# A change to a kernel

A Trainium2 kernel in Tile. Each change is traced through the code before it is run; then its result is given, and at the end why.

## The inputs

From the reference program:

~~~python
D_MODEL = 1024
BATCH = 1
SEQ = 256
DEPTH = 2
GRID_W = 64
CTX_LEN = 256
D_FF = 2816
N_MOD = 9
N_BRANCH = 3
FOURIER_GROUPS = 4
FOURIER_CH = 64
RET_HEADS = 6
RET_QK = 32
RET_V = 64
RET_CHUNK = 128
DIFF_HEADS = 6
DIFF_QK = 32
DIFF_V = 64
Q_BLOCK = 128
ROPE_BASE = 10000.0
EPS = 1e-6
F_W = FOURIER_GROUPS * FOURIER_CH
RET_QW = RET_HEADS * RET_QK
RET_VW = RET_HEADS * RET_V
DIFF_QW = DIFF_HEADS * 2 * DIFF_QK
DIFF_VW = DIFF_HEADS * DIFF_V
D_IN = F_W + 2 * RET_QW + 2 * RET_VW + 2 * DIFF_QW + DIFF_VW + N_BRANCH * D_MODEL
kernel_name = "hybrid_fourier_retention_diffattn_dit"
_drawn_inputs = setup_inputs
def setup_inputs(seed: int = 0) -> dict:
    key = jax.random.key(seed)
    ks = jax.random.split(key, 20)
    f32 = jnp.float32
    def nrm(k, shape, scale):
        return jax.random.normal(k, shape, f32) * scale
    base_logit = jnp.log(2.0 ** (5.0 + jnp.arange(RET_HEADS, dtype=f32)) - 1.0)
    return {
        "x": nrm(ks[0], (BATCH, SEQ, D_MODEL), 1.0),
        "c": nrm(ks[1], (BATCH, D_MODEL), 1.0),
        "ctx": nrm(ks[2], (BATCH, CTX_LEN, D_MODEL), 1.0),
        "c_ctx": nrm(ks[3], (D_MODEL,), 1.0),
        "w_ada": nrm(ks[4], (DEPTH, D_MODEL, N_MOD * D_MODEL), 0.5 * D_MODEL ** -0.5),
        "b_ada": nrm(ks[5], (DEPTH, N_MOD * D_MODEL), 0.02),
        "norm_g": 1.0 + nrm(ks[6], (DEPTH, 3, D_MODEL), 0.02),
        "ffn_w1": nrm(ks[7], (DEPTH, 2, D_MODEL, D_FF), D_MODEL ** -0.5),
        "ffn_w3": nrm(ks[8], (DEPTH, 2, D_MODEL, D_FF), D_MODEL ** -0.5),
        "ffn_w2": nrm(ks[9], (DEPTH, 2, D_FF, D_MODEL), D_FF ** -0.5),
        "w_in": nrm(ks[10], (DEPTH, D_MODEL, D_IN), D_MODEL ** -0.5),
        "ret_decay_logit": base_logit + nrm(ks[11], (DEPTH, 2, RET_HEADS), 0.01),
        "diff_lambda": nrm(ks[12], (DEPTH, 4, DIFF_QK), 0.1),
        "diff_subln": 1.0 + nrm(ks[13], (DEPTH, DIFF_V), 0.02),
        "w_branch_f": nrm(ks[14], (DEPTH, F_W, D_MODEL), F_W ** -0.5),
        "w_branch_r": nrm(ks[15], (DEPTH, RET_VW, D_MODEL), RET_VW ** -0.5),
        "w_branch_d": nrm(ks[16], (DEPTH, DIFF_VW, D_MODEL), DIFF_VW ** -0.5),
        "w_out": nrm(ks[17], (DEPTH, D_MODEL, D_MODEL), D_MODEL ** -0.5),
        "final_g": 1.0 + nrm(ks[18], (D_MODEL,), 0.02),
    }
def setup_inputs(seed=0):
    import zlib
    import numpy as np
    out = dict(_drawn_inputs(seed))
    spreads = {}
    factors = {'norm_g': 5.538, 'diff_subln': 26.972, 'final_g': 8.547}
    for name, (base, spread) in spreads.items():
        noise = np.random.default_rng([zlib.crc32(name.encode()), seed]).standard_normal(out[name].shape)
        drawn = base * np.exp(spread * noise) if base else spread * noise
        out[name] = jnp.asarray(drawn.astype(out[name].dtype))
    for name, factor in factors.items():
        out[name] = (out[name] * factor).astype(out[name].dtype)
    return out
~~~

## The kernel

This version passes the check below. Parts that the changes do not touch are left out, as marked.

~~~python
import math
from contextlib import ExitStack, contextmanager
from itertools import zip_longest
import numpy as np
import concourse.bass as bass
import concourse.tile as tile
from concourse import mybir
from concourse._compat import with_exitstack
F32 = mybir.dt.float32
F32R = mybir.dt.float32r
AF = mybir.ActivationFunctionType
ALU = mybir.AluOpType
AX = mybir.AxisListType
P = 128
D = 1024
KD = D // P
L = 256
NTOK = 2 * L
DEPTH = 2
DFF = 2816
KF = DFF // P
NMOD = 9
# ... lines 23 to 28 left out
O_F, O_RQ, O_RK, O_RV, O_RG, O_DQ, O_DK, O_DV, O_GT = 0, 256, 448, 640, 1024, 1408, 1792, 2176, 2560
def _constants():
# ... lines 31 to 56 left out
    for g in range(2):
        s = slice(64 * g, 64 * g + 64)
# ... lines 59 to 61 left out
    th = 2 * np.pi * ((t[:, None] * t[None, :]) % L) / L
    nrm = 1.0 / math.sqrt(L * 64)
    cl = np.stack([np.cos(th) * nrm, -np.sin(th) * nrm], 1)
    out["k_dftl"] = np.ascontiguousarray(cl.reshape(2, P, 2, L).transpose(1, 0, 2, 3)).astype(f32)
    return out
@with_exitstack
def dit_kernel(ctx: ExitStack, tc: tile.TileContext, I: dict, out: bass.AP):
    nc = tc.nc
    v, s, te, gp, sy = nc.vector, nc.scalar, nc.tensor, nc.gpsimd, nc.sync
# ... lines 71 to 80 stand in the diff
    ps = ctx.enter_context(tc.tile_pool(name="ps", bufs=2, space=bass.MemoryType.PSUM))
    def zone(i, dt=F32):
        return tz.tile([P, 3 * D], dt, tag=f"t{i}", name=f"zone{i}")
    def half_zone(i, dt=F32):
        return sp.tile([P, 3 * NTOK], dt, tag=f"v{i}", name=f"half{i}")
    def weight_places(n):
        z = [zone(i, F32R).rearrange("p (a k n) -> p a k n", a=3, k=4) for i in range(2)]
        if n == 2:
            return [(z[0][:, 0], z[0][:, 1]), (z[1][:, 0], z[1][:, 1])]
        return [(z[0][:, i], z[1][:, i]) for i in range(n)]
    def psum(name):
        return ps.tile([P, 2, 512], F32, tag="ps", name=name)
    def psum_bg(name):
        return ps.tile([P, 2, 512], F32, tag="psf", name=name)
# ... lines 95 to 134 left out
    for l in range(DEPTH):
        modT.append(const.tile([P, NMOD, KD, 2], F32, name=f"modT{l}"))
        biasT.append(const.tile([P, NMOD * KD], F32, name=f"biasT{l}"))
    amod = [const.tile([P, 3, KD, 2], F32, name=f"amod{l}") for l in range(DEPTH)]
    gmod = [const.tile([P, 3, KD, 2], F32, name=f"gmod{l}") for l in range(DEPTH)]
# ... lines 140 to 154 left out
    def ada_first(q, c32):
# ... lines 156 to 158 left out
                      xi.tile([P, 2, 2, L], F32, tag="wada", name="wada", bufs=15))
# ... lines 160 to 163 left out
        for k in range(KD):
            for m in range(2):
                for b in range(2):
                    r = 32 * (2 * m + b)
                    te.matmul(pa[r:r + 32, 0, 0:P], c32[:, k, :], ws[k // 2][:, k % 2, m, b * P:(b + 1) * P],
                              start=(k == 0), stop=(k == KD - 1), tile_position=(0, r))
            if k % 2:
                yield
        mrow = qrow
        v.tensor_copy(mrow, pa[:, 0, 0:P])
        te.transpose(pa[:, 1, 0:P], mrow, ident)
        k2 = slice(2 * q, 2 * q + 2)
        v.tensor_tensor(modT[0][:, 0:2, k2], pa[:, 1, 0:P].rearrange("p (m b r) -> p m b r", m=2, b=2)[:, :, :, 0:2],
                        biasT[0][:, 0:16].rearrange("p (m k) -> p m k", m=2)[:, :, k2].unsqueeze(3)
                        .to_broadcast([P, 2, 2, 2]), ALU.add)
# ... lines 179 to 209 stand in the diff
            try:
                next(pending[0])
                n -= 1
            except StopIteration:
                pending.pop(0)
    def weave(main, fill, share):
        due = 0.0
        live = True
        for _ in main:
            due += share
            while live and due >= 1:
                due -= 1
                live = next(fill, "end") != "end"
        for _ in fill:
            pass
    def load_raw(srcs, nk, n):
        raw = wr.tile([P, nk, n], F32, tag="wr", name="wraw")
        o = 0
        for src in srcs:
            wd = src.shape[-1]
            sy.dma_start(raw[:, :, o:o + wd], src)
            o += wd
        return raw
    def split(srcs, nk, n, own=None, eng=v):
        raw = load_raw(srcs, nk, n) if isinstance(srcs, list) else srcs
        if own:
            hi, lo = own[0][:, 0:nk], own[1][:, 0:nk]
        else:
            hi = wh.tile([P, nk, n], F32R, tag="whi", name="whi")
            lo = wh.tile([P, nk, n], F32R, tag="wlo", name="wlo")
        split_act(hi, lo, raw, eng)
        return hi, lo
    def rowsof(w, k0, nk, c0, n):
        return w[k0 * P:(k0 + nk) * P, c0:c0 + n].rearrange("(k p) n -> p k n", p=P)
    def mm3(o, wt, k, c0, x, start, stop):
        hi, lo = wt
        xh, xl = x
        a, b = hi[:, k, c0:c0 + P], lo[:, k, c0:c0 + P]
        te.matmul(o, a, xh, start=start, stop=False)
        te.matmul(o, a, xl, start=False, stop=False)
        te.matmul(o, b, xh, start=False, stop=stop)
    def split_act(hi, lo, src, eng=v):
        s.copy(hi, src)
        eng.tensor_tensor(lo, src, hi.bitcast(F32), ALU.subtract)
# ... lines 254 to 258 left out
    class Stats:
        def __init__(self, name):
            self.name, self.n, self.more = name, [0, 0], []
            self.acc = sm.tile([P, NTOK], F32, tag="acc", name=f"acc_{name}", bufs=1)
        def add(self, k, t, apart=False):
            c = slice(t * L, (t + 1) * L)
            if self.n[t] == 0:
                s.activation(self.acc[:, c], X[0][:, k, c], AF.Square)
            else:
                sq = sm.tile([P, L], F32, tag="sq", name="sq")
                s.activation(sq, X[0][:, k, c], AF.Square)
                if apart:
                    self.more.append(sq)
                else:
                    v.tensor_tensor(self.acc[:, c], self.acc[:, c], sq, ALU.add)
            self.n[t] += 1
        def close(self, t):
            c = slice(t * L, (t + 1) * L)
            assert self.n[t] == KD
            ms = psum_bg(f"ms_{self.name}{t}")[:, 0, 0:L]
            te.matmul(ms, ones, self.acc[:, c], start=True, stop=not self.more)
            for sq in self.more:
                te.matmul(ms, ones, sq, start=False, stop=True)
            tmp = sm.tile([P, L], F32, tag="sq", name="rtmp")
            rsqrt(self.acc[:, c], tmp, ms)
# ... lines 284 to 292 stand in the diff
            c = slice(t * L, (t + 1) * L)
            h = self.raw[t, k] = sm.tile([P, L], F32, tag="h", name="h", bufs=4)
            v.tensor_tensor(h, X[0][:, k, c], st.acc[:, c], ALU.mult)
        def parts(self, tks, quick=False):
            l, n = self.l, self.n
            for t, k in tks:
                h, a, b = self.raw[t, k], amod[l][:, n, k, t:t + 1], modT[l][:, 3 * n, k, t:t + 1]
                if quick:
                    v.tensor_scalar(h, h, a, b, op0=ALU.mult, op1=ALU.add)
                else:
                    s.activation(h, h, AF.Identity, scale=a, bias=b)
            for t, k in tks:
                hi = self.hi[:, k, t * L:(t + 1) * L]
# ... lines 306 to 314 left out
        def done(self):
            with tc.issue_after(self.last_act.ins), tc.issue_after(self.last_dve.ins):
                yield
    class Entry(Norm):
        def __init__(self, name, l, n, nt, weights, accs, early=False):
            super().__init__(name, l, n, nt)
            self.weights, self.gets, self.accs, self.early = weights, accs, [], early
        def prepare(self, pool):
            self.places()
            self.chunks = self.weights()
            if self.early:
                self.xh, self.xl = (pool.tile([P, KD, L + 2], F32R, name=x) for x in ("xh", "xl"))
# ... lines 327 to 333 left out
        def finish(self, st):
            self.cols = sm.tile([P, 2, 2], F32, tag="cols", name="cols", bufs=1)
            for i, acc in enumerate(self.accs):
                v.tensor_copy(self.cols[:, i], acc[:, :, L])
                v.tensor_tensor(X[0][:, 2 * i:2 * i + 2, L:], acc[:, :, 0:L],
                                st.acc[:, 0:L].unsqueeze(1).to_broadcast([P, 2, L]), ALU.mult)
        def gated(self, gt):
            for m in range(2):
                s.activation(gt[:, m], X[0][:, m, L:], AF.Silu, bias=self.cols[:, 0, m:m + 1])
            for m in range(2):
                v.scalar_tensor_tensor(gt[:, m], X[0][:, 2 + m, L:], self.cols[:, 1, m:m + 1], gt[:, m],
                                       op0=ALU.add, op1=ALU.mult)
        def product(self, t, k):
            c = slice(t * L, (t + 1) * L)
            hi, lo = self.hi, self.lo
            if self.early:
                c, hi, lo = slice(0, L + 2), self.xh, self.xl
            if not self.accs:
                self.accs = [get(name) for get, name, _ in self.gets]
            for acc, chunks, (_, _, tiles) in zip(self.accs, self.chunks, self.gets):
                wt, k0, _ = chunks[k // 4]
                for m in range(tiles):
                    mm3(acc[:, m, c], wt, k - k0, m * P, (hi[:, k, c], lo[:, k, c]), k == 0, k == KD - 1)
    class Output:
        def prepare(self, pool):
            self.xg = hp.tile([P, KD, L], F32, tag="hhi", name="xg")
            self.out = hp.tile([P, 2, D], F32, tag="hlo", name="ot")
# ... lines 361 to 391 left out
        eng = mybir.EngineType
        with tc.manual_schedule(engines={eng.PE, eng.DVE, eng.Activation}):
# ... lines 394 to 416 left out
        with tc.manual_schedule(engines={eng.PE, eng.DVE, eng.Activation}):
# ... lines 418 to 436 left out
    def residual(gate, d, t, acc):
        c = slice(t * L, (t + 1) * L)
        v.scalar_tensor_tensor(X[0][:, d, c], acc, gate[:, d, t:t + 1], X[0][:, d, c],
                               op0=ALU.mult, op1=ALU.add)
    def product(acc, chunks, x, nt):
        last = chunks[-1][1] + chunks[-1][2] - 1
        for wt, k0, n in chunks:
            for k in range(n):
                for m in range(2):
                    mm3(acc[:, m, 0:nt], wt, k, m * P, (x[0][:, k0 + k, 0:nt], x[1][:, k0 + k, 0:nt]),
                        k0 + k == 0, k0 + k == last)
    def run(gen):
        for _ in gen:
            pass
    def load(w, kt, c0, r0=0, places=None):
# ... lines 452 to 459 stand in the diff
                accs = {}
                def prod(t, d, a=0, b=KF):
                    c = slice(t * L, (t + 1) * L)
                    if a == 0:
                        accs[t, d] = (psum, psum_bg)[d]("py")[:, 0, 0:L]
                    for wt, k0, n in chunks:
                        for k in range(max(a - k0, 0), min(b - k0, n)):
                            mm3(accs[t, d], wt, k, d * P, (x[0][:, k0 + k, c], x[1][:, k0 + k, c]),
                                k0 + k == 0, k0 + k == kt - 1)
                def res(t, d):
                    residual(gate, 2 * cg + d, t, accs[t, d])
                    st.add(2 * cg + d, t, apart=(nt == L and d == 1))
                handover(prod, res, nt // L, st, entry)
            else:
                acc = psum("py")
                for k in range(0, kt, 4):
                    n = min(4, kt - k)
                    wt = split([rowsof(w, r0 + k, n, cg * 2 * P, 2 * P)], n, 2 * P)
                    for i in range(n):
                        for m in range(2):
                            mm3(acc[:, m, 0:nt], wt, i, m * P, (x[0][:, k + i, 0:nt], x[1][:, k + i, 0:nt]),
                                k + i == 0, k + i == kt - 1)
                    yield
                for t in range(nt // L):
                    for d in range(2):
                        residual(gate, 2 * cg + d, t, acc[:, d, t * L:(t + 1) * L])
                        if st is not None:
                            st.add(2 * cg + d, t)
# ... lines 488 to 493 stand in the diff
            q = [[(x[:, 4 * c:4 * c + 4, 0:L], x[:, 4 * c:4 * c + 4, L:]) for x in (hi, lo)] for c in range(2)]
# ... lines 495 to 634 stand in the diff
        mixer_consts.update(perm=cload("k_perm", [P, 2, P]), rope=cload("k_rope", [P, 4, L]),
                            dist=cload("k_dist", [P, 384]))
    lgs, lams, slns = [], [], []
    def mixer_scalars(l):
        z = sm.tile([P, 12], F32, tag="z", name="z", bufs=1)
        sy.dma_start(z, I["ret_decay_logit"][l].rearrange("a h -> (a h)").unsqueeze(0).to_broadcast([P, 12]))
        e = sm.tile([P, 12], F32, tag="z1", name="z1", bufs=1)
        v.tensor_scalar_mul(e, z, -1.0)
        v.tensor_tensor(e, e, z, ALU.min)
        s.activation(e, e, AF.Exp)
        r = sm.tile([P, 12], F32, tag="z2", name="z2", bufs=1)
# ... lines 646 to 688 left out
    def mixer_entry(l):
        first = [[(O_RQ, P)], [(O_RK, P)]], [[(O_RQ + P, 64), (O_RK + P, 64)], [(O_DK, P)]]
        return Entry(f"m{l}", l, 1, NTOK, lambda: [[(in_weights(l, sg, c), 4 * c, 4) for c in range(2)] for sg in first],
                     [(psum, "pj", 2), (psum, "pj", 2)])
    def mixer(l, nq, entry, mods, then):
        nt = NTOK
# ... lines 695 to 697 left out
        hhi, hlo = entry.hi, entry.lo
        win = I["w_in"][l]
        st = Stats(f"m{l}")
# ... lines 701 to 707 left out
        def proj(segs, n, evac):
            acc = psum_bg("pj")
            for c in range(2):
                wt = in_weights(l, segs, c)
                for k in range(4):
                    kk = 4 * c + k
                    for j in range(len(segs)):
                        mm3(acc[:, j, 0:n], wt, k, j * P, hx(kk, n), kk == 0, kk == KD - 1)
                drain()
                if c == 0:
                    yield
            for j in range(len(segs)):
                evac(j, acc[:, j, 0:n])
            yield
        with tc.tile_pool(name=f"mx{l}", bufs=1) as mp:
            z0, z1 = zone(0), zone(1)
            def within(z, o, n, w):
# ... lines 725 to 731 stand in the diff
            mixed = [None, mp.tile([P, 4, nq], F32, name=f"mixB{l}") if shared else X[0][:, 0:4, L:NTOK]]
            ml = ExitStack()
            mq = ml.enter_context(tc.tile_pool(name=f"mq{l}", bufs=1))
            mt = ml.enter_context(tc.tile_pool(name=f"mt{l}", bufs=2))
            def roped(dst, a, n, which, parts):
                rt = mt.tile([P, 2, L], F32, tag="rt", name="rt")
                raw, t1 = rt[:, 0], rt[:, 1]
                s.copy(raw, a[:, 0:L])
                if n > L:
                    for t, (p0, p1) in zip(dst, parts):
                        s.copy(t[0:p1 - p0, L:n], a[p0:p1, L:n])
                def rotate():
                    pp = psum_bg("pp")
# ... lines 745 to 773 left out
            def stack_places():
                if shared:
                    both = xp.tile([P, KD, NTOK], F32R, tag="x", name="qk")
# ... lines 777 to 779 left out
            def stack(q, k, qs, ks, heads, tags):
                ENG = (v.tensor_copy, s.copy)
                n = 0
                for src, dst, lows in ((k, ks, (0, 0, 1)), (q, qs, (0, 1, 0))):
                    w, rows = dst.shape[-1], slice(0, 32 * heads)
                    part = [(mt if tags[i] == "rt" else mq).tile([P, NTOK], F32R, tag=tags[i], name=f"part{i}")[rows, 0:w]
# ... lines 786 to 845 left out
                dftc = wr.tile([P, 2, P], F32, tag="wr", name="dftc")
                sy.dma_start(dftc, I["k_dftc"])
                dftl = wr.tile([P, 2, 2, L], F32, tag="wr", name="dftl")
# ... lines 849 to 992 left out
            wb = [(I["w_branch_f"][l], 2), (I["w_branch_r"][l], 3), (I["w_branch_d"][l], 3)]
            def merged(n, get, pool):
                w, nk = wb[n]
# ... lines 996 to 998 left out
                for d in range(0, KD, 2):
                    acc = get("pg")
                    for c in range(2):
                        wt = split([rowsof(win, 4 * c, 4, O_GT + n * D + d * P, 256)], 4, 256)
# ... lines 1003 to 1011 left out
                    gts = [pool.tile([P, NTOK], F32, tag=f"g{m}", name="gt")[:, 0:nq] for m in range(2)]
                    for m in range(2):
                        s.activation(gts[m], acc[:, m, 0:nq], AF.Tanh, scale=0.5)
                    wt = split([rowsof(w, 0, nk, d * P, 256)], nk, 256, eng=gp)
                    def branch(d=d, gts=gts, wt=wt):
                        acc = get("pb")
# ... lines 1018 to 1020 left out
                        for m in range(2):
                            o, gt = mixed[d // 4][:, d % 4 + m], gts[m]
                            to = o if n == 0 else gt
                            v.scalar_tensor_tensor(to, gt, 1.0, acc[:, m, 0:nq], op0=ALU.add, op1=ALU.mult)
                            if n > 0:
                                v.tensor_tensor(o, o, gt, ALU.add)
                    late = branch
                late()
                yield
            def fills():
                yield from merged(0, psum_bg, mq)
                yield from merged(1, psum_bg, mq)
            weave(attention(), fills(), 0.6 if nq > L else 1.1)
            readout(2, attention_out)
            ml.close()
            if shared:
                X[0] = xp.tile([P, KD, NTOK], F32, tag="x", name="xT")
# ... lines 1038 to 1053 stand in the diff
        entry.places()
        v.memset(c32, 0.0)
        st = Stats("x")
        w13 = I["ffn_w1"][0, 0], I["ffn_w3"][0, 0]
        eng = mybir.EngineType
        with tc.manual_schedule(engines={eng.PE, eng.DVE, eng.Activation}):
            s.activation(warm, eps, AF.Silu)
            ms = ms4
            raw = [load_raw([rowsof(w, 0, 4, 0, 2 * P)], 4, 2 * P) for w in w13]
            steps = [ada_first(q, c32) for q in range(4)]
# ... lines 1064 to 1097 left out
            for q in range(4):
                more = steps[q + 1] if q < 3 else iter(())
# ... lines 1100 to 1105 left out
                if q < 3:
                    for tk in tks[q + 1]:
                        entry.scale(st, *tk)
                for i, k in enumerate((2 * q, 2 * q + 1)):
                    for acc, wt in zip(entry.accs, chunks):
                        for m in range(2):
                            mm3(acc[:, m, :], wt, k % 4, m * P, (entry.hi[:, k], entry.lo[:, k]), k == 0, k == KD - 1)
                        next(more, None)
        xin.close()
        return entry
    load_tokens(2)
    load_tokens(3)
# ... lines 1118 to 1124 stand in the diff
            mixer_scalars(l)
    after = ffn_entry(0, 1, NTOK)
# ... lines 1127 to 1138 stand in the diff
    import concourse.bacc as _bacc
    from concourse.bass_utils import run_bass_kernel_spmd as _run
    nc = _bacc.Bacc("TRN2", target_bir_lowering=False, num_devices=1, dynamic_dma_scratch_size=2048)
    arrays, args = {}, {}
    for name in _INS:
        arrays[name] = np.ascontiguousarray(inputs[name])
    arrays.update(_constants())
    for name, a in arrays.items():
        args[name] = nc.dram_tensor(name, a.shape, mybir.dt.from_np(a.dtype), kind="ExternalInput").ap()
    o = nc.dram_tensor("out", (1, L, D), F32, kind="ExternalOutput").ap()
# ... lines 1149 to 1152 left out
~~~

## The check

Each version is built for the chip and then run in the instruction-level simulator with its race detector on. The run must end, and the outputs must be finite and agree with the reference within bounds. A version can fail by a data race, a semaphore race, a deadlock, NaN or inf, wrong values, a read of memory that it has not written, or a refusal by the build. The simulator fills memory that was never written with NaN and refuses most reads of bytes that still belong to an earlier tile. Tile gives a tile its slot at its first write; tiles of one tag take their slots in the order in which the code first writes them, while other ready work may be reordered; a deadlock over slots is found when the kernel is built.

## Change 1, to the kernel above

~~~diff
--- before.py
+++ after.py
@@ -71,10 +71,9 @@
     const = ctx.enter_context(tc.tile_pool(name="const", bufs=1))
     sm = ctx.enter_context(tc.tile_pool(name="sm", bufs=2))
     wr = ctx.enter_context(tc.tile_pool(name="wr", bufs=5))
-    ctx.enter_context(tc.tile_pool(name="pad", bufs=1)).tile([P, 24], F32, name="pad")
     wh = ctx.enter_context(tc.tile_pool(name="wh", bufs=4))
     xp = ctx.enter_context(tc.tile_pool(name="xp", bufs=1, side="right"))
-    ctx.enter_context(tc.tile_pool(name="padr", bufs=1, side="right")).tile([P, 16], F32, name="padr")
+    ctx.enter_context(tc.tile_pool(name="padr", bufs=1, side="right")).tile([P, 8], F32, name="padr")
     hp = ctx.enter_context(tc.tile_pool(name="hp", bufs=1, side="right"))
     tz = ctx.enter_context(tc.tile_pool(name="tz", bufs=1, side="right"))
     sp = ctx.enter_context(tc.tile_pool(name="sp", bufs=1, side="right"))
@@ -179,31 +178,47 @@
         v.scalar_tensor_tensor(amod[0][:, 0, k2], modT[0][:, 1, k2], 1.0,
                                ng[:, 0, 0, k2].unsqueeze(2).to_broadcast([P, 2, 2]), op0=ALU.add, op1=ALU.mult)
         yield
-    def ada(l, m, pool):
-        acc = pool.tile([P, 2, D], F32, tag="aacc", name="aacc")
-        for k in range(KD):
-            w = wr.tile([P, D], F32, tag="wr", name="wada")
-            sy.dma_start(w, I["w_ada"][l, k * P:(k + 1) * P, m * D:(m + 1) * D])
+    def ada_load(l, m, k):
+        w = wr.tile([P, D], F32, tag="wr", name="wada")
+        sy.dma_start(w, I["w_ada"][l, k * P:(k + 1) * P, m * D:(m + 1) * D])
+        return w
+    def ada(mods, pool, made=None):
+        steps = [(l, m, k) for l, m in mods for k in range(KD)]
+        ahead = ada_load(*steps[0]) if steps else None
+        for n, (l, m, k) in enumerate(steps):
+            w, ahead = ahead, ada_load(*steps[n + 1]) if n + 1 < len(steps) else None
+            if k == 0:
+                acc = pool.tile([P, 2, D], F32, tag="aacc", name="aacc")
             for t in range(2):
                 if k == 0:
                     v.tensor_scalar_mul(acc[:, t], w, cs[:, k, t:t + 1])
                 else:
                     v.scalar_tensor_tensor(acc[:, t], w, cs[:, k, t:t + 1], acc[:, t], op0=ALU.mult, op1=ALU.add)
+            if k == KD - 1:
+                pieces = ada_end(l, m, acc, pool)
+                if made is None:
+                    for _ in pieces:
+                        pass
+                else:
+                    made.append(pieces)
             yield
+    def ada_end(l, m, acc, pool):
         pa = psum_bg(f"pa{l}_{m}")
         for q in range(4):
             te.matmul(pa[32 * q:32 * q + 32, 0, :], ones32, acc[:, q % 2, (q // 2) * 512:(q // 2 + 1) * 512],
                       start=True, stop=True, tile_position=(0, 32 * q))
+        yield
         mrow = pool.tile([P, 512], F32, tag="mrow", name="mrow")
         v.tensor_copy(mrow, pa[:, 0, :])
+        yield
         for b in range(4):
             te.transpose(pa[:, 1, b * P:(b + 1) * P], mrow[:, b * P:(b + 1) * P], ident)
+        yield
         v.tensor_tensor(modT[l][:, m].rearrange("p (h b) t -> p h b t", h=2),
                         pa[:, 1, :].rearrange("p (b h t r) -> p h b t r", b=4, h=2, t=2)[:, :, :, :, 0],
                         biasT[l][:, 8 * m:8 * m + 8].rearrange("p (h b) -> p h b", h=2).unsqueeze(3)
                         .to_broadcast([P, 2, 4, 2]), ALU.add)
         modulated(l, m)
-        yield
     pending = []
     def background(n):
         while n > 0 and pending:
@@ -284,9 +299,9 @@
     class Norm:
         def __init__(self, name, l, n, nt):
             self.name, self.l, self.n, self.nt = name, l, n, nt
-            self.raw, self.shift = {}, 16 if name == "m0" else 0
+            self.raw, self.shift = {}, 80 if name == "m0" else 0
         def places(self):
-            self.hi, self.lo = (hp.tile([P, KD * NTOK + 32], F32R, tag=x, name=f"{x}_{self.name}")
+            self.hi, self.lo = (hp.tile([P, KD * NTOK + 128], F32R, tag=x, name=f"{x}_{self.name}")
                                 [:, self.shift:self.shift + KD * NTOK].rearrange("p (k n) -> p k n", k=KD)
                                 for x in ("hhi", "hlo"))
         def scale(self, st, t, k):
@@ -452,8 +467,8 @@
         return [(split([rowsof(w, r0 + k, min(4, kt - k), c0, 2 * P)], min(4, kt - k), 2 * P,
                        places and places[k // 4]), k, min(4, kt - k))
                 for k in range(0, kt, 4)]
-    def to_residual(w, kt, x, nt, gate, st, pool, places, r0=0, entry=None):
-        for cg in range(4):
+    def to_residual(w, kt, x, nt, gate, st, pool, places, r0=0, entry=None, cgs=range(4)):
+        for cg in cgs:
             if st is not None and cg == 3:
                 chunks = load(w, kt, cg * 2 * P, r0, places(-(-kt // 4)))
                 entry.prepare(pool)
@@ -488,6 +503,57 @@
     def ffn_entry(l, f, nt):
         return Entry(f"f{l}{f}", l, 2 * f, nt, lambda: [load(w[l, f], KD, 0) for w in (I["ffn_w1"], I["ffn_w3"])],
                      [(psum, "p1", 2), (psum_bg, "p3", 2)], early=(nt == L))
+    class Unit:
+        def __init__(self, mm, prep, load=None, takes=0, gives=0, now=(), end=(), cost=1.0, need=None):
+            self.mm, self.prep, self.load, self.takes, self.gives = mm, prep, load, takes, gives
+            self.now, self.end, self.cost, self.need = now, end, cost, need
+    def pipeline(units, fills, steps, total, made):
+        eng = mybir.EngineType
+        scale = total / sum(u.cost for u in units[:-3])
+        li = pi = out = did = 0
+        want = 0.0
+        def step():
+            return next(steps, "end") != "end"
+        def finish(everything=False):
+            while made:
+                if next(made[0], "end") == "end":
+                    made.pop(0)
+                if not everything:
+                    return
+        with tc.manual_schedule(engines={eng.PE, eng.DVE, eng.Activation}):
+            for i in range(len(units) + 1):
+                prev = units[i - 1] if i else None
+                if prev:
+                    if prev.need is not None:
+                        while did < prev.need and step():
+                            did += 1
+                        finish(True)
+                    for f in prev.now:
+                        f()
+                while pi < min(len(units), i + 4):
+                    while li < len(units) and (li <= pi or out + units[li].takes <= 3):
+                        if units[li].load:
+                            units[li].load()
+                        out += units[li].takes
+                        li += 1
+                    units[pi].w = units[pi].prep()
+                    out -= units[pi].gives
+                    pi += 1
+                for f in fills.get(i, ()):
+                    f()
+                finish()
+                if i < len(units):
+                    want += units[i].cost * scale
+                    while did < min(total, int(want + 1e-6)) and step():
+                        did += 1
+                if prev:
+                    for f in prev.end:
+                        f()
+                if i < len(units):
+                    units[i].mm(units[i].w)
+            while step():
+                pass
+            finish(True)
     class Forms:
         def __init__(self, norm, fp):
             hi, lo = norm.hi, norm.lo
@@ -495,140 +561,206 @@
             (h11, h12), (l11, l12) = q[0]
             (h21, h22), (l21, l22) = q[1]
             z = [zone(i, F32R).rearrange("p (a k n) -> p a k n", a=3, k=4) for i in range(2)]
-            t = [half_zone(i)[:, 0:D].rearrange("p (k n) -> p k n", k=4) for i in range(2)]
+            self.half = [half_zone(i) for i in range(2)]
+            self.w1 = sp.tile([P, NTOK], F32, tag="w1", name="w1")
+            t = [x[:, 0:D].rearrange("p (k n) -> p k n", k=4) for x in self.half]
             t.append(fp.tile([P, 2, D], F32, tag="aacc", name="ft")[:, 0].rearrange("p (k n) -> p k n", k=4))
             def whole(o, a, b):
                 v.tensor_tensor(o, a.bitcast(F32), b.bitcast(F32), ALU.add)
-            whole(t[0], h11, l11)
-            whole(t[1], h12, l12)
-            whole(t[2], h22, l22)
-            v.tensor_tensor(t[0], t[0], t[1], ALU.subtract)
-            v.tensor_tensor(t[1], t[2], t[1], ALU.subtract)
-            split_act(z[0][:, 0], z[1][:, 0], t[0])
-            split_act(z[0][:, 2], z[1][:, 2], t[1])
-            v.scalar_tensor_tensor(t[0], t[0], -1.0, t[2], op0=ALU.mult, op1=ALU.subtract)
-            whole(t[1], h21, l21)
-            split_act(z[0][:, 1], z[1][:, 1], t[0])
-            v.scalar_tensor_tensor(t[0], t[0], -1.0, t[1], op0=ALU.mult, op1=ALU.subtract)
-            self.fourth = lambda: split_act(h12, l12, t[0])
+            def neg(a, b):
+                v.scalar_tensor_tensor(a, a, -1.0, b, op0=ALU.mult, op1=ALU.subtract)
+            self.fills = {
+                1: [lambda: whole(t[0], h11, l11), lambda: whole(t[1], h12, l12)],
+                2: [lambda: whole(t[2], h22, l22), lambda: v.tensor_tensor(t[0], t[0], t[1], ALU.subtract),
+                    lambda: v.tensor_tensor(t[1], t[2], t[1], ALU.subtract)],
+                3: [lambda: split_act(z[0][:, 0], z[1][:, 0], t[0]), lambda: split_act(z[0][:, 2], z[1][:, 2], t[1])],
+                4: [lambda: neg(t[0], t[2]), lambda: whole(t[1], h21, l21)],
+                5: [lambda: split_act(z[0][:, 1], z[1][:, 1], t[0]), lambda: neg(t[0], t[1])],
+                8: [lambda: split_act(h12, l12, t[0])]}
             self.b11, self.b21, self.b22, self.t4 = (h11, l11), (h21, l21), (h22, l22), (h12, l12)
             self.t1, self.t2, self.t3 = ((z[0][:, i], z[1][:, i]) for i in range(3))
             self.n = 0
         def places(self):
-            if self.n == 0:
-                self.half = [half_zone(i) for i in range(2)]
-                self.w1 = sp.tile([P, NTOK], F32, tag="w1", name="w1")
             return [x[:, 2 * NTOK:] for x in self.half] + [self.w1]
         def sum_place(self):
             self.n += 1
             return self.half[self.n % 2][:, 0:D].rearrange("p (k n) -> p k n", k=4)
-    def seven(fm, wa, wb, c0, gt, fp):
-        q1, p5, w1 = fm.places()
-        pab, pc = psum("p1"), psum_bg("p3")
-        b, c, a = pab[:, 0], pab[:, 1], pc[:, 0]
-        def raw(w, i):
-            return load_raw([rowsof(w, 4 * i, 4, c0, 2 * P)], 4, 2 * P)
+    def seven(fm, wa, wb, c0, fp, done):
+        x = {}
+        def raw(name, w, i):
+            def load():
+                x[name] = load_raw([rowsof(w, 4 * i, 4, c0, 2 * P)], 4, 2 * P)
+            return load
         def both(tag, first, second):
-            t = fp.tile([P, 4, 2 * P], F32, tag=tag, name=tag, bufs=2)
+            t = x[tag] = fp.tile([P, 4, 2 * P], F32, tag=tag, name=tag, bufs=2)
             sy.dma_start(t, rowsof(first[0], 4 * first[1], 4, c0, 2 * P))
             gp.dma_start(t, rowsof(second[0], 4 * second[1], 4, c0, 2 * P), accum_op=ALU.add)
-            return t
-        def part(o, w, x, first=False):
-            whi, wlo = split(w, 4, 2 * P)
-            for k in range(4):
-                for m in range(2):
-                    om, cm = o[:, m * L:(m + 1) * L], slice(m * P, (m + 1) * P)
-                    for n, (wt, xt) in enumerate(((whi, x[0]), (whi, x[1]), (wlo, x[0]))):
-                        te.matmul(om, wt[:, k, cm], xt[:, k], start=(first and k == m == n == 0),
-                                  stop=(k == 3 and m == 1 and n == 2), skip_group_check=True)
-        a11 = raw(wa, 0)
-        part(b, a11, fm.b11, True)
-        s.copy(q1, b)
-        s1 = both("s1", (wb, 0), (wb, 1))
-        s3 = both("s3", (wb, 0), (wa, 0))
-        part(c, s1, fm.t1, True)
-        s.copy(p5, c)
-        s2 = fm.sum_place()
-        v.tensor_tensor(s2, s1, a11, ALU.add)
-        part(b, s2, fm.t2)
-        s.copy(w1, b)
-        a12 = raw(wa, 1)
-        part(a, a12, fm.b21, True)
-        v.tensor_tensor(q1, a, q1, ALU.add)
-        part(b, s3, fm.t3)
-        v.tensor_tensor(p5, b, p5, ALU.add)
-        s4 = fm.sum_place()
-        v.tensor_tensor(s4, s2, a12, ALU.add)
-        part(c, s4, fm.b22)
-        v.tensor_tensor(w1, c, w1, ALU.add)
-        g1, g2 = gt[:, :, 0:L], gt[:, :, L:]
-        q1, p5, w1, b3 = (x.rearrange("p (m n) -> p m n", m=2) for x in (q1, p5, w1, b))
-        s.activation(g1, q1, AF.Silu)
-        s.activation(g2, w1, AF.Silu)
-        v.scalar_tensor_tensor(g2, p5, -1.0, g2, op0=ALU.mult, op1=ALU.mult)
-        part(b, raw(wb, 1), fm.t4)
-        v.scalar_tensor_tensor(g1, b3, -1.0, g1, op0=ALU.mult, op1=ALU.mult)
-    def ffn(l, f, nt, norm, mods, then):
+        def first_loads():
+            both("s1", (wb, 0), (wb, 1))
+            raw("a11", wa, 0)()
+            both("s3", (wb, 0), (wa, 0))
+        def whole(name):
+            return lambda: split(x[name], 4, 2 * P)
+        def summed(name, a, b):
+            def prep():
+                x[name] = fm.sum_place()
+                v.tensor_tensor(x[name], x[a], x[b], ALU.add)
+                return split(x[name], 4, 2 * P)
+            return prep
+        def part(bank, form, first=False):
+            def mm(wt):
+                if bank == "b" and first:
+                    x["q1"], x["p5"], x["w1"] = fm.places()
+                    pab, pc = psum("p1"), psum_bg("p3")
+                    x["b"], x["c"], x["a"] = pab[:, 0], pab[:, 1], pc[:, 0]
+                for k in range(4):
+                    for m in range(2):
+                        om, cm = x[bank][:, m * L:(m + 1) * L], slice(m * P, (m + 1) * P)
+                        for n, (w, f) in enumerate(((0, 0), (0, 1), (1, 0))):
+                            te.matmul(om, wt[w][:, k, cm], form[f][:, k], start=(first and k == m == n == 0),
+                                      stop=(k == 3 and m == 1 and n == 2), skip_group_check=True)
+            return mm
+        def keep(place, bank):
+            return lambda: s.copy(x[place], x[bank])
+        def add(place, bank):
+            return lambda: v.tensor_tensor(x[place], x[bank], x[place], ALU.add)
+        def two(y):
+            return y.rearrange("p (m n) -> p m n", m=2)
+        def silu(h, place):
+            def f():
+                if h == 0:
+                    x["gt"] = fp.tile([P, 2, NTOK], F32, tag="gt", name="gt")
+                s.activation(x["gt"][:, :, h * L:(h + 1) * L], two(x[place]), AF.Silu)
+            return f
+        def gate(h, by):
+            def f():
+                g = x["gt"][:, :, h * L:(h + 1) * L]
+                v.scalar_tensor_tensor(g, two(x[by]), -1.0, g, op0=ALU.mult, op1=ALU.mult)
+            return f
+        cost = 0.14
+        return [
+            Unit(part("b", fm.b11, True), whole("a11"), first_loads, 1, 0, [keep("q1", "b")], cost=cost),
+            Unit(part("c", fm.t1, True), whole("s1"), None, 0, 0, [keep("p5", "c")], cost=cost),
+            Unit(part("b", fm.t2), summed("s2", "s1", "a11"), None, 0, 1, [keep("w1", "b")], cost=cost),
+            Unit(part("a", fm.b21, True), whole("a12"), raw("a12", wa, 1), 1, 0, [add("q1", "a")], [silu(0, "q1")], cost=cost),
+            Unit(part("b", fm.t3), whole("s3"), None, 0, 0, [add("p5", "b")], cost=cost),
+            Unit(part("c", fm.b22), summed("s4", "s2", "a12"), None, 0, 1, [add("w1", "c")], [silu(1, "w1")], cost=cost),
+            Unit(part("b", fm.t4), whole("a22"), raw("a22", wb, 1), 1, 1, [gate(0, "b"), gate(1, "p5")],
+                 [lambda: done(x["gt"])], cost=cost)]
+    def ffn_both(l, f, norm, mods, then, first):
         hhi, hlo = norm.hi, norm.lo
         w1, w3, w2 = I["ffn_w1"][l, f], I["ffn_w3"][l, f], I["ffn_w2"][l, f]
         st = Stats(f"f{l}{f}")
-        both = nt == NTOK
+        gate = gmod[l][:, f]
         with tc.tile_pool(name=f"ffn{l}{f}", bufs=1) as fp:
-            pending[:] = [ada(*m, fp) for m in mods]
-            due = [0.0]
-            rates = (1.5, (len(mods) * (KD + 1) - 16) / 20)
-            done = [0]
-            def tick(rate):
-                due[0] += rate
-                n = int(due[0] + 1e-6)
-                due[0] -= n
-                done[0] += n
-                with norm.done():
-                    background(n)
+            g = {x: None for x in ("hi", "lo")}
+            def places():
+                for x in g:
+                    g[x] = fp.tile([P, 8, NTOK], F32R, tag=f"g{x}", name=f"g{x}")
+            def to(j):
+                def done(gt):
+                    if j == 0:
+                        places()
+                    split_act(g["hi"][:, 2 * j:2 * j + 2], g["lo"][:, 2 * j:2 * j + 2], gt)
+                return done
+            def chunk(w, r, n, c0, acc, start, stop, xs, **more):
+                x = {}
+                def load():
+                    x["w"] = load_raw([rowsof(w, r, n, c0, 2 * P)], n, 2 * P)
+                def mm(wt):
+                    o, (xh, xl, k0) = acc(), xs()
+                    for k in range(n):
+                        for m in range(2):
+                            mm3(o[:, m], wt, k, m * P, (xh[:, k0 + k], xl[:, k0 + k]), start and k == 0, stop and k == n - 1)
+                return Unit(mm, lambda: split(x["w"], n, 2 * P), load, 1, 1, **more)
+            def ordinary(c):
+                x = {}
+                def acc(name):
+                    def get():
+                        if name not in x:
+                            x[name] = {"p1": psum, "p3": psum_bg}[name](name)
+                        return x[name]
+                    return get
+                def silu():
+                    x["gt"] = fp.tile([P, 2, NTOK], F32, tag="gt", name="gt")
+                    s.activation(x["gt"], x["p1"], AF.Silu)
+                def gated():
+                    v.tensor_tensor(x["gt"], x["gt"], x["p3"], ALU.mult)
+                us = []
+                for n, (w, name) in enumerate(((w1, "p1"), (w3, "p3"))):
+                    for i in range(2):
+                        more = {"cost": 0.5 if c > 1 else 0.3}
+                        if i and name == "p1":
+                            more["end"] = [silu]
+                        elif i:
+                            more.update(now=[gated], end=[lambda: to(c)(x["gt"])])
+                        us.append(chunk(w, 4 * i, 4, c * 2 * P, acc(name), i == 0, i == 1,
+                                        lambda i=i: (hhi, hlo, 4 * i), **more))
+                return us
+            def down(cg, r0, kt, last, need):
+                x = {}
+                def acc():
+                    if not x:
+                        x["py"] = psum("py")
+                    return x["py"]
+                def added():
+                    for t in range(2):
+                        for d in range(2):
+                            residual(gate, 2 * cg + d, t, x["py"][:, d, t * L:(t + 1) * L])
+                def stats():
+                    for t in range(2):
+                        for d in range(2):
+                            st.add(2 * cg + d, t)
+                us = []
+                for k in range(0, kt, 4):
+                    n = min(4, kt - k)
+                    more = {"cost": 0.3 * n}
+                    if k + n == kt:
+                        more.update(now=[added], end=[stats] if last else [], need=need)
+                    us.append(chunk(w2, r0 + k, n, cg * 2 * P, acc, k == 0, k + n == kt,
+                                    lambda k=k: (g["hi"], g["lo"], k), **more))
+                return us
+            p1, p3 = norm.accs
+            gt = fp.tile([P, 2, NTOK], F32, tag="gt", name="gt")
+            s.activation(gt, p1, AF.Silu)
+            v.tensor_tensor(gt, gt, p3, ALU.mult)
+            to(0)(gt)
+            fm = Forms(norm, fp)
+            units = ordinary(1) + ordinary(2)
+            for c0, c1 in ((3, 4), (4, 8), (8, 11)):
+                g0 = 0 if c0 == 3 else c0
+                for c in range(c0, c1):
+                    units += seven(fm, w1, w3, c * 2 * P, fp, to(c - g0))
+                for cg in range(4 if c1 < KF // 2 else 3):
+                    units += down(cg, 2 * g0, 2 * (c1 - g0), c1 == KF // 2, KD if first and cg == g0 == 0 else None)
+            made = []
+            with norm.done():
+                pipeline(units, fm.fills, ada(mods, fp, made), KD * len(mods), made)
+            for _ in to_residual(w2, 6, (g["hi"], g["lo"]), NTOK, gate, st, fp, weight_places, 16, then, (3,)):
+                pass
+        return st
+    def ffn(l, f, norm, then):
+        hhi, hlo = norm.hi, norm.lo
+        w1, w3, w2 = I["ffn_w1"][l, f], I["ffn_w3"][l, f], I["ffn_w2"][l, f]
+        st = Stats(f"f{l}{f}")
+        with tc.tile_pool(name=f"ffn{l}{f}", bufs=1) as fp:
             def weights(n):
-                if both:
-                    return weight_places(n)
                 return [tuple(fp.tile([P, 4, 2 * P], F32R, name=f"e{i}{x}") for x in ("hi", "lo")) for i in range(n)]
-            for g0, g1 in ((0, 4), (4, 8), (8, 11)) if both else ((0, 6), (6, 11)):
-                nk = 2 * (g1 - g0)
-                if both:
-                    ghi = fp.tile([P, 8, NTOK], F32R, tag="ghi", name="ghi")
-                    glo = fp.tile([P, 8, NTOK], F32R, tag="glo", name="glo")
-                else:
-                    ghi, glo = (zone(i, F32R).rearrange("p (k n) -> p k n", k=12) for i in range(2))
+            for g0, g1 in ((0, 6), (6, 11)):
+                ghi, glo = (zone(i, F32R).rearrange("p (k n) -> p k n", k=12) for i in range(2))
                 for g in range(g0, g1):
                     j = slice(2 * (g - g0), 2 * (g - g0) + 2)
-                    gt = fp.tile([P, 2, NTOK], F32, tag="gt", name="gt")[:, :, 0:nt]
-                    if both and g > 2:
-                        seven(fm, w1, w3, g * 2 * P, gt, fp)
-                        split_act(ghi[:, j, 0:nt], glo[:, j, 0:nt], gt)
-                        tick(1)
-                        continue
+                    gt = fp.tile([P, 2, L], F32, tag="gt", name="gt")
                     p1, p3 = norm.accs if g == 0 else (psum("p1"), psum_bg("p3"))
                     if g > 0:
                         for acc, w in ((p1, w1), (p3, w3)):
-                            product(acc, load(w, KD, g * 2 * P), (hhi, hlo), nt)
-                            if g == 2:
-                                tick(rates[0])
-                                tick(rates[0])
-                    if g == 0 and norm.early:
+                            product(acc, load(w, KD, g * 2 * P), (hhi, hlo), L)
+                        s.activation(gt, p1[:, :, 0:L], AF.Silu)
+                        v.tensor_tensor(gt, gt, p3[:, :, 0:L], ALU.mult)
+                    else:
                         norm.gated(gt)
-                    else:
-                        s.activation(gt, p1[:, :, 0:nt], AF.Silu)
-                        v.tensor_tensor(gt, gt, p3[:, :, 0:nt], ALU.mult)
-                    split_act(ghi[:, j, 0:nt], glo[:, j, 0:nt], gt)
-                    if both and g == 1:
-                        with norm.done():
-                            fm = Forms(norm, fp)
-                    if both and g == 2:
-                        fm.fourth()
-                if both and g0 == 0:
-                    tick(max(0, KD + 1 - done[0]))
-                for _ in to_residual(w2, nk, (ghi, glo), nt, gmod[l][:, f], st if g1 == KF // 2 else None, fp, weights,
-                                     2 * g0, then):
-                    if both:
-                        tick(rates[1])
-        assert not pending or next(pending[0], None) is None
+                    split_act(ghi[:, j], glo[:, j], gt)
+                run(to_residual(w2, 2 * (g1 - g0), (ghi, glo), L, gmod[l][:, f], st if g0 else None, fp, weights, 2 * g0, then))
         return st
     mixer_consts = {}
     def load_mixer_consts():
@@ -725,7 +857,7 @@
                 return z[:, o:o + n * w].rearrange("p (n w) -> p n w", n=n)
             br = [within(z0, 0, 2, nq), within(z0, 2 * nq, 3, nq), within(z1, 0, 3, nq)]
             dv = within(z1, 3 * nq, 4, HEADS * DV)
-            pending[:] = [ada(*m, mp) for m in mods]
+            pending[:] = [ada(mods, mp)]
             def tick(n=1):
                 with entry.done():
                     background(n)
@@ -1038,16 +1170,16 @@
                 sy.dma_start(X[0], kept)
             with tc.tile_pool(name=f"mm{l}", bufs=1) as mm:
                 if not shared:
-                    mm.tile([P, 16], F32, name="pad")
+                    mm.tile([P, 48], F32, name="pad")
                 for n, _ in enumerate(merged(2, psum_bg, mm)):
-                    tick(n % 4 > 0)
+                    tick(n % 4 > 1)
                 mhi = mm.tile([P, KD, nq], F32R, name="mhi")
                 mlo = mm.tile([P, KD, nq], F32R, name="mlo")
                 for d in range(0, KD, 2):
                     split_act(mhi[:, d:d + 2, 0:nq], mlo[:, d:d + 2, 0:nq], mixed[d // 4][:, d % 4:d % 4 + 2])
                 for n, _ in enumerate(to_residual(I["w_out"][l], KD, (mhi, mlo), nq, gmod[l][:, 2], st, mm, weight_places,
                                                   entry=then)):
-                    tick(2)
+                    tick()
         return st
     def start():
         entry = ffn_entry(0, 0, NTOK)
@@ -1118,7 +1250,7 @@
     bias = load_bias(0)
     after = start()
     entry = mixer_entry(0)
-    ffn(0, 0, NTOK, after, [(0, m) for m in range(2, 6)], entry)
+    ffn_both(0, 0, after, [(0, m) for m in range(2, 6)], entry, True)
     load_mixer_consts()
     with after.done():
         for l in range(DEPTH):
@@ -1127,12 +1259,12 @@
     mixer(0, NTOK, entry, [(0, m) for m in (6, 7)], after)
     load_bias(1)()
     entry = ffn_entry(1, 0, NTOK)
-    ffn(0, 1, NTOK, after, [(0, 8)] + [(1, m) for m in range(4)], entry)
+    ffn_both(0, 1, after, [(0, 8)] + [(1, m) for m in range(4)], entry, True)
     after = mixer_entry(1)
-    ffn(1, 0, NTOK, entry, [(1, m) for m in range(4, 9)], after)
+    ffn_both(1, 0, entry, [(1, m) for m in range(4, 9)], after, False)
     entry = ffn_entry(1, 1, L)
     mixer(1, L, after, [], entry)
-    ffn(1, 1, L, entry, [], Output())
+    ffn(1, 1, entry, Output())
 _INS = ["x", "c", "ctx", "c_ctx", "w_ada", "b_ada", "norm_g", "ffn_w1", "ffn_w3", "ffn_w2", "w_in",
         "ret_decay_logit", "diff_lambda", "diff_subln", "w_branch_f", "w_branch_r", "w_branch_d", "w_out", "final_g"]
 def kernel(**inputs):
~~~

### Trace

1. The hunks in order.
   - Pools: `pad` goes and `padr` falls from 16 to 8 floats.
   - `ada` becomes one generator over all (l, m, k), with one load ahead in tag `wr`. `ada_end` yields between its PE and DVE pieces. Tags are `aacc`, `mrow` and `psf`.
   - `Norm`: `shift` goes from 16 to 80, and `hhi`/`hlo` are 128 longer than `KD * NTOK` instead of 32.
   - `to_residual` gains `cgs`.
   - `Unit` and `pipeline` are new. `pipeline` runs inside `tc.manual_schedule` for PE, DVE and Activation.
   - `Forms` now returns a table of deferred operations, `fills`. Its temporaries are `half_zone` views and one tile of tag `aacc`.
   - `seven` becomes a list of seven units (tags `s1`, `s3`, `gt`, `whi`/`wlo`, `wr`).
   - `ffn` splits into `ffn_both` and `ffn`.
   - `mixer`: one generator in `pending`, other tick counts, and a pad of 48 floats.
   - The calls: `ffn_both` three times, `ffn` once.

2. Shapes of the places. `KD * NTOK + 128` is 4224 floats, and shift 80 ends at 4176, which is inside. The two tiles grow by 96 floats each, 768 bytes together, against 96 + 32 bytes taken from the pads. The full SBUF total cannot be formed because many tiles stand in omitted lines.

3. Weight slots in `wh`, 4 each of `whi` and `wlo`. Question: can a prep wait for a later matmul? `while pi < min(len(units), i + 4)` prepares units 0 to 3 at i = 0, filling the four slots. At i = 1 it prepares unit 4, which needs unit 0's slot; `units[i].mm(units[i].w)` of trip 0 has already been issued on PE. At i = 20, unit 23 takes unit 19's slot in the same way. The order has no cycle.

4. Slots of `wr`, 5 in all. The units hold at most 3 under `out + units[li].takes <= 3`. `ada` holds `w` and `ahead`, which is 2, so the sum is 5. In `seven`, `a11` is taken at the first unit and given back at the third, after the `s2` sum reads it; `a12` goes back at the sixth, `a22` at the seventh. The bound covers these live ranges on the printed lines.

5. In-place form four. Fill 8 is `split_act(h12, l12, t[0])`, which overwrites part of `norm.hi`. The ordinary units are 0 to 3 (group 1) and 4 to 7 (group 2). Unit 7's matmul is issued at trip 7, and fill 8 comes at trip 8 before that trip's matmul. The ordinary readers are therefore ahead of it. The first reader as `fm.t4` is unit 14, which comes later.

6. The half zones. `sum_place` first returns `half[1]` for unit 10, prepared at trip 7. The last read of `t[1]` is the second `neg` in fill 5. It next returns `half[0]` for unit 13, prepared at trip 10, after fill 8 has read `t[0]`. The views `x[:, 2 * NTOK:]` start at 1024 and the sums end at 1024, so `q1` and `p5` are disjoint from the sums. This closes.

7. Tag `gt`, one slot. Group 0's `gt` is written and split before the pipeline. Later ones are created in an `end` action (`silu`), and the preceding `to(...)` has been issued by then. For seven, creation is at its fourth unit's end and the last read at its seventh unit's end, so the next seven begins after it. No overlap.

8. Tag `aacc`, one slot in `fp` (`bufs=1`). Two kinds of tile share it.
   - `Forms`: `t.append(fp.tile([P, 2, D], F32, tag="aacc", name="ft")...)`, called `t[2]`.
   - `ada`: `acc = pool.tile([P, 2, D], F32, tag="aacc", name="aacc")`, with `pool` being `fp` through `ada(mods, fp, made)`.

   `t[2]` is first written in fill 2 by `whole(t[2], h22, l22)`. It is read in fill 2 by the second subtract, and last in fill 4 by `neg(t[0], t[2])`. Question: does the first ada step come before trip 4's fills?

9. The ada count, first call, with `mods` (0,2) to (0,5), so `total` = 32.
   - Ordinary costs are 4 x 0.3 = 1.2 and 4 x 0.5 = 2.0.
   - There are 8 sevens (c = 3, 4 to 7, 8 to 10) of 7 x 0.14 = 0.98, giving 7.84.
   - Down groups one and two: 4 column groups x 2 chunks x 1.2 = 9.6 each, 19.2 together.
   - Down group three: 3 x (1.2 + 0.6) = 5.4, less the last three units 0.6 + 1.2 + 0.6 = 2.4, leaving 3.0.
   - The sum is 33.24, so `scale` = 32 / 33.24 = 0.963.

   `want` after trips 0, 1, 2 and 3 is 0.289, 0.578, 0.866 and 1.155. At trip 3 `int(want + 1e-6)` is 1 and `did` is 0, so `step()` runs once.
   `need` is only on later down units and does not change this.

10. What that step issues. `next(steps)` enters with n = 0 and k = 0, creates `acc`, and executes `v.tensor_scalar_mul(acc[:, t], w, cs[:, k, t:t + 1])` on DVE. This is the first write of `acc`, so it needs the `aacc` slot. The slot belongs to `ft` since trip 2 and is released only after all accessors of `ft`, among them trip 4's `neg(t[0], t[2])`.

11. Can DVE run the `neg` first? The whole loop stands in `with tc.manual_schedule(engines={eng.PE, eng.DVE, eng.Activation})`, which includes DVE and, by its name and engine list, keeps the written order there. Both instructions are on `v`. The Trainium skill states that VectorE's queue is strict FIFO. The multiply of trip 3 waits for the `neg` of trip 4, which stands behind it on the same queue. No other engine can read `t[2]` in its stead, and a second slot does not exist. This is a cycle over one slot.

12. Test for an escape: does the order of first writes differ? `ft` is first written at trip 2 and `acc` at trip 3, so `acc` is second and cannot go ahead. Had it gone first, `acc` would stay live through eight steps plus `ada_end`, and `ft` would block behind it instead. In the removed code all `ft` reads were issued inside `Forms.__init__`, before the first tick of group 2, so this overlap is new.

13. The second call has 5 mods and `total` = 40: `scale` is 1.203 and `want` reaches 1.083 at trip 2. The step then follows fill 2 in the same trip, still before fill 4, and the same cycle arises. The third call also has 5 mods and fails the same way.

14. Remaining places, briefly. PSUM: `pa` takes a `psf` slot in `ada_end` between units. It comes through `finish` one piece per trip while `p3` tiles share the tag with two slots; the pieces advance every trip, so no independent cycle shows. `to_residual` with `cgs` (3,) still reaches `entry.prepare`. The new `ffn` uses `[P, 2, L]` tiles and matching slices.

15. Weighing. The `aacc` cycle is certain on every run order, and a deadlock over slots is found when the kernel is built, before any value exists. The remaining doubt is the unseen space total, which could refuse the build first, and the exact behaviour of `manual_schedule`. The forecast is a deadlock over the single `aacc` slot between `ft` and the first `ada` accumulator.

Verdict before the run: it deadlocks (chance of passing: 8 in 100).

### Result

The version deadlocked.

~~~text
DeadlockException: Deadlock detected!
Tile s1_1471 (needed by I-1472, InstDMACopy from kernel.py::596) is waiting for a slot of tag 's1' (without tag= or offset=, a tile's tag is its name) of pool 'ffn00' (bufs=2); all of that tag's slots are held by s1_1283, s1_743.
Tile s3_1476 (needed by I-1477, InstDMACopy from kernel.py::596) is waiting for a slot of tag 's3' (without tag= or offset=, a tile's tag is its name) of pool 'ffn00' (bufs=2); all of that tag's slots are held by s3_1288, s3_748.
Tile wraw_826 (needed by I-827, InstDMACopy from kernel.py::245) is waiting for a slot of tag 'wr' of pool 'wr' (bufs=5); all of that tag's slots are held by wada_759, wada_761, wraw_707, wraw_746, wraw_791.
Tile aacc_763 (needed by I-764, InstTensorScalarPtr from kernel.py::194) is waiting for a slot of tag 'aacc' (without tag= or offset=, a tile's tag is its name) of pool 'ffn00' (bufs=1); all of that tag's slots are held by ft_619.
If the tiles on a line above must be live at the same time, raise bufs= for their tag or give some of them another tag.
  line 1281, in kernel: with tile.TileContext(nc) as tc:
~~~

## Trying a fix

Steps 8 to 11 found this fault: aacc_763, needed by the InstTensorScalarPtr I-764, waits for the one slot of tag 'aacc' in 'ffn00', held by ft_619. A repair can place the first multiply behind fill 4, the last reader of t[2]; delaying it needs no space.

~~~diff
--- before.py
+++ after.py
@@ -545,5 +545,5 @@
                 if i < len(units):
                     want += units[i].cost * scale
-                    while did < min(total, int(want + 1e-6)) and step():
+                    while i > 3 and did < min(total, int(want + 1e-6)) and step():
                         did += 1
                 if prev:
~~~

Trip 4 issues its fills before its steps, so the last read of ft precedes the first accumulator write on DVE in all three calls. The first call then owes one step and the others two, with at most five wr tiles live. Later a trip may start a new accumulator before the old one's PE matmuls; the PE work in front of them seems independent of it. Left-out mixer lines and the unseen space total remain the main risks. Chance of passing: 66 in 100.

The patched version read memory that it had not written, or went out of bounds.

~~~text
RuntimeError: Attempt to read data for sbuf tensor amod0_121 (id: 23) accessed memory that's uninitialized
~~~

### A second try, on top of the first

The slot deadlock is gone; it hid a read of unwritten bytes of `amod0_121`. The message names no reader. Entry m0 reads `amod[0][:, 1]`, and `pipeline` ends with every step and `finish(True)` before it. Entry f01 reads `amod[0][:, 2]`, likely written by `modulated(0, 7)`. `ada` makes mods (0,6) and (0,7) in 2 x 8 = 16 steps, but nothing in `mixer` forces the last one. The change cut the residual loop from `tick(2)` to `tick()`: six yields stand before `cg == 3`, so 12 steps became 6, and `n % 4 > 1` cuts the merged ticks too. Likely the total stays below 16. A repair must finish the generator before f01 reads `amod[0][:, 2]`; before `entry.prepare` and the handover is early enough. The sixth yield, n = 5, is the last place; draining there needs no guess at left-out yields.

~~~diff
--- before.py
+++ after.py
@@ -1180,5 +1180,5 @@
                 for n, _ in enumerate(to_residual(I["w_out"][l], KD, (mhi, mlo), nq, gmod[l][:, 2], st, mm, weight_places,
                                                   entry=then)):
-                    tick()
+                    tick(1 if n < 5 else 2 * KD)
         return st
     def start():
~~~

Up to 16 steps at n = 5 exhaust the generator whatever the earlier ticks did, so both modulations are written in program order before f01 reads them; with no mods the generator ends at once. The drain puts several loads and one ada_end in a burst, through wr, aacc and psf slots whose other holders partly stand in left-out lines. The second and third ffn_both calls are also unproven, and the reader was identified by elimination. Chance of passing: 71 in 100.

The patched version passed the check.

The run confirms both patches together, in the simulator and not on a chip; neither it nor the message names the reader of `amod0`. That the merged and earlier ticks fall short is a guess at left-out lines. The patch cures both faults. It gives up the ada steps before trip 4, and part of the even spread of mixer steps: whatever remains at n = 5 is issued in one burst.

## Why change 1 failed

The deciding rule is one slot for the tag, kept until all accessors of its tile are done, with DVE in written order. The slot count is the pool's `bufs=1`; the order is read from the name and engine list of `manual_schedule`. Before the change `Forms.__init__` issued all reads of `ft` before its first tick.

The second fault has another rule: a value made by background steps must be written in program order before its reader. A count of ticks gives that only when the ticks cover the steps. The removed code needed 18 steps for two mods, and its six residual yields offered up to 12; the new `ada` needs 16, and those yields gave 6. The rest had to come from ticks that partly stand in left-out lines. Exhausting the generator before the last column group makes the order independent of that sum, and the pass after that one line bears out a shortfall there as the likely cause.

On a chip. The build stops while the instructions are being ordered, so no program exists and nothing reaches a chip.

The trace in hindsight. Steps 8 to 11 decided the first result: the shared `aacc` tag, the count reaching 1.155 at trip 3, and the `neg` of trip 4 behind it on DVE. Step 11 rested on a reading of `manual_schedule` by its name, which the deadlock bears out. The separate cycles that step 13 expects in the second and third calls were never observed alone. Step 1 listed the other tick counts of the mixer, but no step set them against the 16 ada steps, and that shortfall is the likely second fault. Step 15 was therefore wrong to limit the remaining doubt to the space total and `manual_schedule`. The open space total of step 2 did not stop a build. The patched version keeps the shared tag and starts ada at trip 4.

To carry over. When operations that were issued together become deferred fills interleaved by a cost count, find, for each tag, the first write that needs a slot which a tile with deferred reads still holds, and compare its trip with the trip of the last of those reads. Where an engine that keeps written order issues both, the write must not come first. When tick counts change, also check that the steps which write a value are all issued before its first reader.
